# A change to a kernel

A Trainium2 kernel in raw Bass for eight cores. Each change is traced through the code before it is run; then its result is given, and at the end why.

## The inputs

From the reference program:

~~~python
D_MODEL = 1024
BATCH = 16
SEQ = 4096
DEPTH = 1
CHUNK = 128
SG_HEADS = 8
SG_WIDTH = D_MODEL
SG_HEAD_DIM = SG_WIDTH // SG_HEADS
CV_WIDTH = D_MODEL
CV_K = 31
FFN_DIM = 2816
FFN_K = 3
EPS = 1e-6
IN_COLS = 2 * SG_WIDTH + 2 * CV_WIDTH + 2 * D_MODEL
def setup_inputs(seed: int = 0) -> dict:
    key = jax.random.key(seed)
    ks = jax.random.split(key, 20)
    f32 = jnp.float32
    L, D = DEPTH, D_MODEL
    def nrm(k, shape, scale):
        return jax.random.normal(k, shape, f32) * scale
    return {
        "x": jax.random.normal(ks[0], (BATCH, SEQ, D), f32),
        "norm1_g": 1.0 + nrm(ks[1], (L, D), 0.02),
        "w_in": nrm(ks[2], (L, D, IN_COLS), D ** -0.5),
        "sg_ln_g": 1.0 + nrm(ks[3], (L, SG_WIDTH), 0.02),
        "sg_ln_b": nrm(ks[4], (L, SG_WIDTH), 0.02),
        "sg_w": nrm(ks[5], (L, SG_HEADS, CHUNK, CHUNK), CHUNK ** -0.5),
        "sg_b": 1.0 + nrm(ks[6], (L, SG_HEADS, CHUNK), 0.1),
        "w_a_out": nrm(ks[7], (L, SG_WIDTH, D), SG_WIDTH ** -0.5),
        "cv_dw_w": nrm(ks[8], (L, CV_K, CV_WIDTH), CV_K ** -0.5),
        "cv_dw_b": nrm(ks[9], (L, CV_WIDTH), 0.02),
        "cv_ln_g": 1.0 + nrm(ks[10], (L, CV_WIDTH), 0.02),
        "cv_ln_b": nrm(ks[11], (L, CV_WIDTH), 0.02),
        "w_b_out": nrm(ks[12], (L, CV_WIDTH, D), CV_WIDTH ** -0.5),
        "w_o": nrm(ks[13], (L, D, D), D ** -0.5),
        "norm2_g": 1.0 + nrm(ks[14], (L, D), 0.02),
        "w_up": nrm(ks[15], (L, D, 2 * FFN_DIM), D ** -0.5),
        "ffn_dw_w": nrm(ks[16], (L, FFN_K, FFN_DIM), FFN_K ** -0.5),
        "ffn_dw_b": nrm(ks[17], (L, FFN_DIM), 0.02),
        "w_down": nrm(ks[18], (L, FFN_DIM, D), FFN_DIM ** -0.5),
        "final_g": 1.0 + nrm(ks[19], (D,), 0.02),
    }
~~~

## The kernel

This version passes the check below. Parts that the changes do not touch are left out, as marked.

~~~python
import numpy as np
from contextlib import ExitStack
import concourse.bass as bass
import concourse.mybir as mybir
from concourse.bass_utils import run_bass_kernel_spmd
F32 = mybir.dt.float32
BF16 = mybir.dt.bfloat16
AF = mybir.ActivationFunctionType
ALU = mybir.AluOpType
D = 1024
SEQ = 4096
NSEQ = 2
T = 512
NT = SEQ // T
NK = NSEQ * NT
# ... lines 16 to 21 left out
OUT = 98
NWQ = 42
NWIN = NSEQ * NWQ
HGR = OUT * (NWQ - 1) + 128
# ... lines 26 to 28 left out
GLEN = 128 * D + 256
# ... lines 30 to 44 left out
class Banks:
    def __init__(self):
        self.at = {}
        self.fills = [0] * 8
        self.turn = 0
    def rotate(self, key, nbank):
        b = self.turn % nbank
        self.turn = (b + 1) % nbank
        self.put(key, b)
# ... lines 54 to 78 stand in the diff
            for n in CONV_IN.get(16 * k + s, ()):
                P.rotate(("cv", n), 8)
        for hd in range(8):
            P.rotate(("u", k, hd), 8)
            if hd >= 2:
                P.rotate(("mix", k, hd - 2), 8)
            for n in CONV_IN.get(16 * k + 8 + hd, ()):
                P.rotate(("cv", n), 8)
        for hd in range(6, 8):
            P.rotate(("mix", k, hd), 8)
    for k in range(NK):
        for ob in range(8):
            P.rotate(("ga", k, ob), 6)
            P.rotate(("gb", k, ob), 6)
            P.rotate(("ya", k, ob), 6)
            if k == 0 and ob < 2:
                for j in (2 * ob, 2 * ob + 1):
                    P.put(("cbt", 0, j, 0), 6)
# ... lines 97 to 105 stand in the diff
            if k + 1 < NK and idx in WO_CBT:
                P.put(("cbt", k + 1, WO_CBT[idx], 0), 6)
                P.put(("cbt", k + 1, WO_CBT[idx], 1), 7)
    for k in range(NK):
        for fb in range(NFB):
# ... lines 111 to 119 stand in the diff
NRING = 9
UP_LAST = {}
for _c in range(5):
    UP_LAST[2 * _c] = ("gB", 4 * _c + 3)
    UP_LAST[2 * _c + 1] = ("val", 4 * _c + 3)
UP_LAST[10] = ("val", NFB - 1)
# ... lines 126 to 128 left out
    at = {}
# ... lines 130 to 144 left out
    return at
def build_nc():
    nc = bass.Bass("TRN2", target_bir_lowering=False)
    dt_in = lambda name, shape: nc.dram_tensor(name, shape, F32, kind="ExternalInput")
    x_d = dt_in("x", [NSEQ, SEQ, D])
    wm = dt_in("wm", [18, 128, 8 * T])
# ... lines 151 to 157 stand in the diff
    nTs = nc.dram_tensor("nTs", [NK, 128, 8 * T], BF16, kind="Internal")
    yaps = nc.dram_tensor("yaps", [NK, 128, 8 * T], BF16, kind="Internal")
    hgs = nc.dram_tensor("hgs", [NSEQ, HGR, D], BF16, kind="Internal")
    tapb = nc.dram_tensor("tapb", [128, GLEN // 128], BF16, kind="Internal")
    cvs = nc.dram_tensor("cvs", [8, OUT, NWIN, 128], F32, kind="Internal")
    hs = nc.dram_tensor("hs", [NSEQ, SEQ, D], F32, kind="Internal")
    n2s = nc.dram_tensor("n2s", [NSEQ, D, SEQ + 2], BF16, kind="Internal")
    wcb = nc.dram_tensor("wcb", [10, 128, 8 * T], BF16, kind="Internal")
    wupb = nc.dram_tensor("wupb", [11, 128, 8 * T], BF16, kind="Internal")
    wdnb = nc.dram_tensor("wdnb", [2, 128, NFB * T], BF16, kind="Internal")
    P = plan_banks()
    R = plan_ring()
    SB0 = 16512
    with ExitStack() as es:
        def at(name, shape, off, dt=F32):
# ... lines 173 to 179 stand in the diff
        ss = at("ss", [128, 8], 1280); ms = at("ms", [128, 8], 1312); rstd = at("rstd", [128, 8], 1344)
        bst = at("bst", [128, 4, 2, 6], 1376); mv = at("mv", [128, 4, 2], 1568)
        vr = at("vr", [128, 4], 1600); vrs = at("vrs", [128, 4], 1632)
        bst2 = at("bst2", [128, 4, 2, 6], 1664); mv2 = at("mv2", [128, 4, 2], 1856)
        vr2 = at("vr2", [128, 4], 1888); vrs2 = at("vrs2", [128, 4], 1920)
        xt = [at("xt%d" % i, [128, 6, NWIN], 12288 + 1024 * i, BF16) for i in range(4)]
        wsT = at("wsT", [128, D], 2048, BF16)
        Bh = at("Bh", [128, 8, 128], 4096)
# ... lines 188 to 193 stand in the diff
        junk1 = at("junk1", [128, D], 65536, BF16)
        xa = [at("xa%d" % i, [128, 4, D], 100352 + 16384 * i) for i in range(2)]
        wag = [at("wag%d" % i, [128, 8, T], 133120 + 8192 * i, BF16) for i in range(4)]
        zer = at("zer", [128, D], 174080, BF16)
        vbuf = [at("vbuf%d" % i, [128, D], 32768 + 4096 * i) for i in range(2)]
        vhat = at("vhat", [128, 4096], 40960, BF16)
        yapo = at("yapo", [128, 8, T], 49152, BF16)
        ut = [at("ut%d" % i, [128, T], 57344 + 2048 * i) for i in range(3)]
        t1 = [at("t1_%d" % i, [128, T], 63488 + 2048 * i) for i in range(2)]
# ... lines 203 to 209 left out
        xc = at("xc", [128, 4, D], 40960)
        merged = at("merged", [128, 8, T], 57344, BF16)
        n2r = at("n2r", [128, 4096], 65536, BF16)
        n2T = at("n2T", [128, 8, T], 73728, BF16)
        gat = [at("gat%d" % i, [128, T], 90112 + 2048 * i) for i in range(2)]
        gbt = [at("gbt%d" % i, [128, T], 94208 + 2048 * i) for i in range(2)]
        junk2 = at("junk2", [128, D], 98304, BF16)
        cvo = at("cvo", [128, 4, D], 174080)
        cboT = at("cboT", [128, 8, T], 190464, BF16)
        b_rep = at("b_rep", [128, D], 198656)
        cbr = [at("cbr%d" % i, [128, D], 202752 + 2048 * i, BF16) for i in range(2)]
        mat = [at("mat%d" % i, [128, T], 206848 + 2048 * i) for i in range(2)]
        ring = [at("ring%d" % i, [128, 8, T], 100352 + 8192 * i, BF16) for i in range(NRING)]
        n2w = [at("n2w%d" % i, [128, 8, N2W + 2], 174080 + 8256 * i, BF16) for i in range(2)]
        fin = at("fin", [128, 4, D], 190592)
        xd = [at("xd%d" % i, [128, 4, D], (16384, 57344)[i]) for i in range(2)]
        act = at("act", [128, NFB * T], 32768, BF16)
        junk3 = at("junk3", [128, D], 55296, BF16)
# ... lines 228 to 240 stand in the diff
        wuv_ld = [sem("wuv_ld%d" % i) for i in range(4)]
        wc_ld = [sem("wc_ld%d" % i) for i in range(10)]
        vec_ld = sem("vec_ld")
        sgb_ld = sem("sgb_ld")
        rep_ld = sem("rep_ld")
        brp_ld = sem("brp_ld")
# ... lines 247 to 250 left out
        nt_st = [sem("nt_st%d" % i) for i in range(2)]
# ... lines 252 to 262 left out
        prep = [sem("prep%d" % i) for i in range(8)]
        r_ld = [sem("r_ld%d" % i) for i in range(NRING)]
        n2_ld = [sem("n2_ld%d" % i) for i in range(2)]
        xd_ld = [sem("xd_ld%d" % i) for i in range(2)]
        out_st = sem("out_st")
        cst_ok = sem("cst_ok")
# ... lines 269 to 276 stand in the diff
        vg_ok = sem("vg_ok")
        vbs_ok = sem("vbs_ok"); vmv_ok = sem("vmv_ok")
        vst_ok = sem("vst_ok")
        vrs_ok = sem("vrs_ok")
        vh_ok = sem("vh_ok")
        ug_ok = sem("ug_ok")
# ... lines 283 to 297 left out
        ns2_d = sem("ns2_d"); ns2_a = sem("ns2_a")
        n2_a = sem("n2_a")
# ... lines 300 to 309 left out
        def rep_row(r):
            return bass.AP(reps_d, r * D, [[0, 128], [1, D]])
# ... lines 312 to 316 left out
                    t = T * i + 128 * j + 127 - p
                    w, m = divmod(t, OUT)
                    n = min(m + 1, 128 - p)
                    yield p, n, j, ((OUT - 1 - m) * NWIN + q * NWQ + w) * 128
                    p += n
        CVO_N = [len(list(cvo_pieces(k))) for k in range(NK)]
# ... lines 323 to 328 stand in the diff
            e.dma_start(out=Bh[:].rearrange("p h i -> p (h i)"), in_=rep_row(4)).then_inc(sgb_ld, 16)
# ... lines 330 to 337 stand in the diff
                e.dma_start(out=nT[k % 2][:].rearrange("p b t -> p (b t)"), in_=nTs.ap()[k]).then_inc(nt_ld[k % 2], 16)
            def load_wc(i):
                e.wait_ge(prep[i % 8], 16 * (i // 8 + 1))
                e.dma_start(out=wc[i][:].rearrange("p b c -> p (b c)"), in_=wcb.ap()[i]).then_inc(wc_ld[i], 16)
            def load_xw(c, q):
                src = bass.AP(hgs, q * HGR * D + c * 128, [[D, 128], [OUT * D, NWQ], [1, 128]])
                e.dma_start(out=xw[c % 2][:, q * NWQ:(q + 1) * NWQ, :], in_=src).then_inc(xw_ld[c % 2], 16)
# ... lines 345 to 352 stand in the diff
            b, u = P[("a", NK - 2, 7)]
            e.wait_ge(full[b], u)
            load_nT(0, 0)
            def load_yapc(k):
                e.wait_ge(ya_st, 16 * (k + 1))
                e.dma_start(out=yapc[:].rearrange("p b t -> p (b t)"), in_=yaps.ap()[k]).then_inc(ya_ld, 16)
# ... lines 359 to 370 left out
            for k in range(NK):
                for s in range(16):
                    for n in CONV_IN.get(16 * k + s, ()):
# ... lines 374 to 385 left out
                if k == 13:
                    e.wait_ge(cv_st, 16 * 8)
                    load_cvo(e, 0)
                    e.dma_start(out=b_rep[:], in_=rep_row(2)).then_inc(brp_ld, 16)
                    e.dma_start(out=g_rep[:], in_=rep_row(1)).then_inc(brp_ld, 16)
# ... lines 391 to 399 left out
                if k == 13:
# ... lines 401 to 403 left out
                    e.dma_start(out=fg_rep[:], in_=rep_row(3)).then_inc(fg_ld, 16)
# ... lines 405 to 411 left out
            for k in range(NK - 1):
# ... lines 413 to 423 left out
                e.wait_ge(ns2_d, 2 * (k + 1))
                e.wait_ge(ns2_a, 2 * (k + 1))
                e.wait_ge(h_st, 16 * (k + 1))
                e.dma_start(out=xc[:], in_=rows_of(x_d, q, i)).then_inc(xc_ld, 16)
            def load_n2w(k):
# ... lines 429 to 431 left out
                src = n2s.ap()[q].rearrange("(cb p) t -> p cb t", p=128)[:, :, i * T:i * T + N2W]
                e.dma_start(out=n2w[k % 2][:, :, 0:N2W], in_=src).then_inc(n2_ld[k % 2], 16)
# ... lines 434 to 479 left out
                        load_ring(("dn", k, half, part))
            e.wait_ge(out_st, 16 * (NK + 3))
        def load_cvo(e, k):
            for p, n, j, off in cvo_pieces(k):
                src = bass.AP(cvs, off, [[NWIN * 128, n], [OUT * NWIN * 128, 8], [1, 128]])
                e.dma_start(out=cvo[p:p + n, j, :].rearrange("p (c d) -> p c d", c=8), in_=src).then_inc(cvo_ld, 16)
# ... lines 486 to 498 stand in the diff
            for i, blk in ((0, G), (1, A)):
                e.dma_start(out=flat(wag[i]), in_=wm.ap()[blk]).then_inc(wag_ld[i], 16)
            def rms_pow(c0, cnt, n, done):
# ... lines 502 to 509 stand in the diff
                if i >= 8:
                    e.wait_ge(prep[i % 8], 16 * (i // 8))
                e.dma_start(out=wcb.ap()[i], in_=wm.ap()[WC[i]]).then_inc(prep[i % 8], 16)
            rms_pow(0, ms_ok, 1, rs_ok)
            e.wait_ge(wag_ld[1], 16)
            for i, blk in ((2, G + 1), (3, A + 1)):
# ... lines 516 to 518 left out
            for k in range(NK):
                q, i = TILES[k]
                if k == 0:
                    rms_pow(0, ms_ok, 2, rs_ok)
# ... lines 523 to 537 left out
                if k + 2 < NK:
                    rms_pow(0, ms_ok, k + 3, rs_ok)
# ... lines 540 to 542 left out
            def yap(k, hd):
# ... lines 544 to 551 left out
                e.tensor_tensor(out=yapo[:, hd, :], in0=t1[hd % 2][:], in1=ut[hd % 3][:], op=ALU.mult).then_inc(yap_ok, 1)
# ... lines 553 to 555 left out
            for k in range(NK):
                for s in range(16):
# ... lines 558 to 565 left out
                    for n in CONV_IN.get(16 * k + s, ()):
# ... lines 567 to 582 left out
            def store_n2(k):
                q, i = TILES[k]
                e.wait_ge(n2_a, 8 * (k + 1))
                dst = n2s.ap()[q].rearrange("(cb p) t -> p cb t", p=128)[:, :, 1 + i * T:1 + (i + 1) * T]
                e.dma_start(out=dst, in_=n2T[:]).then_inc(n2_st, 16)
# ... lines 588 to 608 left out
                    e.dma_start(out=rows_of(out_d, q, i), in_=fin[:]).then_inc(out_st, 16)
                else:
                    for j in range(4):
                        e.wait_ge(fin_ok, 4 * k + j + 1)
                        e.dma_start(out=out_d.ap()[q, i * T + 128 * j:i * T + 128 * (j + 1), :], in_=fin[:, j, :]).then_inc(out_st, 16)
        def act_program(e):
            def square1(k, j):
# ... lines 616 to 643 stand in the diff
                    b, u = P[("g", k, s)]
                    e.wait_ge(full[b], u)
                    if n >= 4:
                        e.wait_ge(hg_ok, n - 3)
                    e.activation(out=sg[n % 4][:], in_=pbs[b][:], func=AF.Sigmoid).then_inc(sig_ok, 1)
                    if k == 0 and 2 <= s <= 3:
                        if s == 2:
                            e.wait_ge(x_ld[1], 16)
# ... lines 652 to 660 stand in the diff
                        square1(k + 2, s - 4)
            def store_yap(k):
                e.wait_ge(yap_ok, 8 * (k + 1))
                e.dma_start(out=yaps.ap()[k], in_=yapo[:].rearrange("p b t -> p (b t)")).then_inc(ya_st, 16)
            def turn(slot):
                for n in CONV_IN.get(slot, ()):
# ... lines 667 to 672 left out
                    e.activation(out=xt[n % 4][:, 0:nch, :], in_=xw[c % 2][:, :, ch:ch + nch].rearrange("p w c -> p c w"),
                                 func=AF.Copy).then_inc(xt_ok, 1)
            for k in range(NK):
                for s in range(8):
# ... lines 677 to 682 left out
                    e.activation(out=vbuf[j % 2][:, half * T:(half + 1) * T], in_=pbs[b][:],
# ... lines 684 to 686 left out
                for hd in range(8):
# ... lines 688 to 697 left out
                    e.activation(out=ut[hd % 3][:], in_=pbs[b][:], func=AF.Gelu_apprx_tanh).then_inc(ug_ok, 1)
# ... lines 699 to 704 left out
            def evac_cb(k, j):
# ... lines 706 to 710 left out
                e.activation(out=cboT[:, 0:4, j * 128:(j + 1) * 128], in_=pbs[b][:].rearrange("p (a b) -> p a b", a=4),
                             func=AF.Copy).then_inc(ct_a, 1)
            def square2(k, j):
                e.wait_ge(h_ok, 8 * k + 4 + j + 1)
                if 4 * k + j:
                    e.wait_ge(sq2_ok, 4 * k + j)
                e.activation(out=junk2[:], in_=xc[:, j, :], func=AF.Square, accum_out=ss[:, 4 + j:5 + j]).then_inc(sq2_ok, 1)
# ... lines 718 to 733 stand in the diff
            for k in range(NK):
                for ob in range(8):
                    n = 8 * k + ob
                    b, u = P[("ga", k, ob)]
                    e.wait_ge(full[b], u)
                    if n >= 2:
                        e.wait_ge(ma_ok, n - 1)
                    e.activation(out=gat[ob % 2][:], in_=pbs[b][:], func=AF.Sigmoid).then_inc(ga_ok, 1)
# ... lines 742 to 745 left out
                    e.activation(out=gbt[ob % 2][:], in_=pbs[b][:], func=AF.Sigmoid).then_inc(gb_ok, 1)
                    if k == 0 and ob < 2:
                        evac_cb(0, 2 * ob)
                        evac_cb(0, 2 * ob + 1)
                        if ob == 0:
                            silu(0, 2)
                            silu(0, 3)
# ... lines 753 to 761 stand in the diff
                    evac_cb(k + 1, 0)
                    silu(k + 1, 2)
                    evac_cb(k + 1, 1)
                    silu(k + 1, 3)
                    evac_cb(k + 1, 2)
                    evac_cb(k + 1, 3)
# ... lines 768 to 780 left out
            for k in range(NK):
                for fb in range(NFB):
# ... lines 783 to 790 left out
                        e.wait_ge(mg_ok, 8 * NK)
                    e.activation(out=gs[n % 3][:, 0:HN], in_=pbs[b][:, 0:HN], func=AF.Copy).then_inc(gA_ok, 1)
                    b, u = P[("gB", k, fb)]
                    e.wait_ge(full[b], u)
                    e.activation(out=gs[n % 3][:, HN:N2W], in_=pbs[b][:, 0:HN], func=AF.Copy).then_inc(gB_ok, 1)
                    if fb >= 1:
# ... lines 797 to 805 stand in the diff
            for j in range(4):
                square3(NK - 1, j)
        def dve_program(e):
            def meansq(c0, cnt, n, done):
# ... lines 810 to 837 stand in the diff
                    half, j = divmod(s, 4)
                    b, u = P[("a", k, s)]
                    e.wait_ge(full[b], u)
                    e.wait_ge(sig_ok, n + 1)
                    if s == 0 and k >= 2:
                        e.wait_ge(hg_st[k % 2], 16 * (k // 2))
                    e.tensor_tensor(out=hgr[k % 2][:, j, half * T:(half + 1) * T], in0=pbs[b][:], in1=sg[n % 4][:],
# ... lines 845 to 854 stand in the diff
                    e.wait_ge(sgb_ld, 16)
                    for hd in range(8):
                        b, u = P[("rows", hd // 4)]
                        e.wait_ge(full[b], u)
                        hh = hd % 4
                        e.scalar_tensor_tensor(out=Bh[:, hd, :], in0=pbs[b][:, hh * 128:(hh + 1) * 128], scalar=sgl_b(hd),
                                               in1=Bh[:, hd, :], op0=ALU.mult, op1=ALU.add).then_inc(bh_ok, 1)
# ... lines 862 to 870 left out
            def ln_b(k, j):
                if k == 0 and j == 0:
                    e.wait_ge(brp_ld, 32)
                e.scalar_tensor_tensor(out=cvo[:, j, :], in0=cvo[:, j, :], scalar=mv2[:, j, 0:1], in1=g_rep[:], op0=ALU.subtract,
                                       op1=ALU.mult).then_inc(ln1_ok, 1)
                e.wait_ge(ln1_ok, 4 * k + j + 1)
                e.wait_ge(lrs_ok, 4 * k + j + 1)
                e.scalar_tensor_tensor(out=cvo[:, j, :], in0=cvo[:, j, :], scalar=vrs2[:, j:j + 1], in1=b_rep[:], op0=ALU.mult,
                                       op1=ALU.add).then_inc(ln2_ok, 1)
            def vhat_row(k, j):
# ... lines 881 to 887 left out
                e.tensor_scalar(out=vhat[:, j * D:(j + 1) * D], in0=vbuf[j % 2][:], scalar1=mv[:, j, 0:1],
                                scalar2=vrs[:, j:j + 1], op0=ALU.subtract, op1=ALU.mult).then_inc(vh_ok, 1)
            def mixed(k, hd):
# ... lines 891 to 898 left out
                e.scalar_tensor_tensor(out=t1[hd % 2][:].rearrange("p (a b) -> p a b", a=4),
                                       in0=pbs[b][:].rearrange("p (a b) -> p a b", a=4), scalar=sgl_g(hd), in1=bh_bc,
                                       op0=ALU.mult, op1=ALU.add).then_inc(t1_ok, 1)
            def conv_out(n):
# ... lines 903 to 910 left out
                e.tensor_tensor(out=stage[0:OUT, :, ch:ch + nch].rearrange("p w c -> p c w"),
                                in0=pbs[b][0:OUT, 0:nch * NWIN].rearrange("p (c w) -> p c w", c=nch),
                                in1=bass.AP(brep, c * 128 + ch, [[D, OUT], [1, nch], [0, NWIN]]),
                                op=ALU.add).then_inc(cv_ok, 1)
            for k in range(NK):
                for s in range(16):
# ... lines 917 to 936 left out
                    for n in CONV_IN.get(16 * k + s, ()):
# ... lines 938 to 940 left out
            def gate_b(k, ob):
# ... lines 942 to 945 left out
                e.tensor_tensor(out=gbt[ob % 2][:], in0=pbs[b][:], in1=gbt[ob % 2][:], op=ALU.mult).then_inc(mb_ok, 1)
# ... lines 947 to 954 left out
            def evac_cb(k, j):
                b, u = P[("cbt", k, j, 1)]
                e.wait_ge(full[b], u)
                if k >= 1 and j == 0:
                    b2, u2 = P[("yb", k - 1, 7)]
                    e.wait_ge(full[b2], u2)
                e.tensor_copy(out=cboT[:, 4:8, j * 128:(j + 1) * 128], in_=pbs[b][:].rearrange("p (a b) -> p a b", a=4)).then_inc(ct_d, 1)
# ... lines 962 to 969 stand in the diff
                for ob in range(8):
                    n = 8 * k + ob
                    b, u = P[("ya", k, ob)]
                    e.wait_ge(full[b], u)
                    e.wait_ge(ga_ok, n + 1)
                    if n >= 2:
                        e.wait_ge(mg_ok, n - 1)
                    e.tensor_tensor(out=mat[ob % 2][:], in0=pbs[b][:], in1=gat[ob % 2][:], op=ALU.mult).then_inc(ma_ok, 1)
# ... lines 978 to 996 left out
                for idx in range(8):
# ... lines 998 to 1000 left out
                    e.tensor_tensor(out=xc[:, j, half * T:(half + 1) * T], in0=pbs[b][:], in1=xc[:, j, half * T:(half + 1) * T],
# ... lines 1002 to 1005 left out
            def final_rows(k, j):
# ... lines 1007 to 1011 left out
                e.scalar_tensor_tensor(out=fin[:, j, :], in0=xd[k % 2][:, j, :], scalar=rstd[:, j:j + 1], in1=fg_rep[:],
                                       op0=ALU.mult, op1=ALU.mult).then_inc(fin_ok, 1)
            def activated(k, fb):
# ... lines 1015 to 1023 left out
                if n == 8:
                    e.wait_ge(h_st, 16 * NK)
                    e.wait_ge(ns2_a, 2 * NK)
                e.tensor_tensor(out=act[:, fb * T:(fb + 1) * T], in0=pbs[b][:], in1=ge[n % 2][:], op=ALU.mult).then_inc(av_ok, 1)
            for k in range(NK):
                for fb in range(NFB):
# ... lines 1030 to 1034 left out
                    e.tensor_scalar(out=c3[:], in0=g3[:, 1:T + 1], scalar1=ftap(fb, 1), scalar2=ftap(fb, 3), op0=ALU.mult,
                                    op1=ALU.add).then_inc(c1_ok, 1)
                    e.wait_ge(c1_ok, 3 * n + 1)
                    e.scalar_tensor_tensor(out=c3[:], in0=g3[:, 0:T], scalar=ftap(fb, 0), in1=c3[:], op0=ALU.mult,
                                           op1=ALU.add).then_inc(c1_ok, 1)
                    e.wait_ge(c1_ok, 3 * n + 2)
                    e.scalar_tensor_tensor(out=c3[:], in0=g3[:, 2:T + 2], scalar=ftap(fb, 2), in1=c3[:], op0=ALU.mult,
# ... lines 1042 to 1054 left out
                for idx in range(8):
# ... lines 1056 to 1058 left out
                    e.tensor_tensor(out=xt[:, j, half * T:(half + 1) * T], in0=pbs[b][:], in1=xt[:, j, half * T:(half + 1) * T],
                                    op=ALU.add).then_inc(o_ok, 1)
            meansq(0, sq3_ok, 4 * NK, ms3_ok)
            for j in range(4):
                final_rows(NK - 1, j)
        freed = {}
# ... lines 1065 to 1073 stand in the diff
                mark(("a", k, s), hg_ok, n)
                mark(("v", k, s), vg_ok, n)
                mark(("u", k, s), ug_ok, n)
                mark(("mix", k, s), t1_ok, n)
                mark(("ga", k, s), ga_ok, n)
                mark(("gb", k, s), gb_ok, n)
                mark(("ya", k, s), ma_ok, n)
                mark(("yb", k, s), mb_ok, n)
                mark(("wo", k, s), h_ok, n)
                mark(("dn", k, s), o_ok, n)
            for j in range(4):
                mark(("cbt", k, j, 0), ct_a, 4 * k + j + 1)
                mark(("cbt", k, j, 1), ct_d, 4 * k + j + 1)
            for fb in range(NFB):
                mark(("gA", k, fb), gA_ok, NFB * k + fb + 1)
                mark(("gB", k, fb), gB_ok, NFB * k + fb + 1)
                mark(("val", k, fb), av_ok, NFB * k + fb + 1)
        for g4 in range(2):
            mark(("rows", g4), bh_ok, 4 * g4 + 4)
        for n in range(NGRP):
            mark(("cv", n), cv_ok, n + 1)
        def pe_program(e):
            def take(key):
                b, u = P[key]
                if u > 1:
# ... lines 1099 to 1124 stand in the diff
                    if k == 0 and j == 0:
                        e.wait_ge(wag_ld[2 * half], 16)
                    group(("g", k, s), lhs, lambda kb: wag[2 * half][:, kb, :])
# ... lines 1128 to 1138 stand in the diff
                        b = take(("rows", g4))
                        e.matmul(pbs[b][:], lhsT=ones[:], rhs=wsT[:, g4 * T:(g4 + 1) * T], start=True, stop=True).then_inc(full[b], 1)
            def conv(slot):
                for n in CONV_IN.get(slot, ()):
                    c, sub, ch, nch = conv_of(n)
                    e.wait_ge(xt_ok, n + 1)
                    if n % 6 == 0:
                        e.wait_ge(tp_ld[sub % 3], 16 * (sub // 3 + 1))
                    b = take(("cv", n))
                    for i in range(nch):
                        lc = ch + i - 32 * (sub % 4)
                        op = e.matmul(pbs[b][:, i * NWIN:(i + 1) * NWIN], lhsT=toep[sub % 3][:, lc * 128:(lc + 1) * 128],
                                      rhs=xt[n % 4][:, i, :], start=True, stop=True)
                    op.then_inc(full[b], 1)
            def mix(k, hd):
                b = take(("mix", k, hd))
                if hd == 0:
                    e.wait_ge(vh_ok, 4 * (k + 1))
                for j in range(4):
                    op = e.matmul(pbs[b][:, j * 128:(j + 1) * 128], lhsT=vhat[:, j * D + hd * 128:j * D + (hd + 1) * 128],
                                  rhs=wsT[:, hd * 128:(hd + 1) * 128], start=True, stop=True)
                op.then_inc(full[b], 1)
            for k in range(NK):
                nt = nT[k % 2]
# ... lines 1163 to 1179 left out
            def cb_T(k, j):
                e.wait_ge(cb_ok, 4 * k + j + 1)
                for hf in range(2):
                    b = take(("cbt", k, j, hf))
                    for i in range(4):
                        kb = 4 * hf + i
                        op = e.matmul(pbs[b][:, i * 128:(i + 1) * 128], lhsT=cbr[j % 2][:, kb * 128:(kb + 1) * 128], rhs=flip[:],
# ... lines 1187 to 1197 left out
            for k in range(NK):
                nt = nT[k % 2]
                e.wait_ge(nt_ld[k % 2], 16 * (NK // 2 + k // 2 + 1))
                for ob in range(8):
# ... lines 1202 to 1206 left out
                    group(("gb", k, ob), col(1, ob), lambda kb: nt[:, kb, :])
                    if ob == 0:
                        e.wait_ge(ya_ld, 16 * (k + 1))
                    group(("ya", k, ob), col(2, ob), lambda kb: yapc[:, kb, :])
                    if k == 0 and ob < 2:
                        cb_T(0, 2 * ob)
# ... lines 1213 to 1223 stand in the diff
                    if k == 0 and j == 0:
                        e.wait_ge(wc_ld[8 + half], 16)
                    b = take(("wo", k, idx))
                    for kb in range(8):
                        if idx == 0:
                            e.wait_ge(mg_ok, 8 * k + kb + 1)
                        op = e.matmul(pbs[b][:], lhsT=merged[:, kb, j * 128:(j + 1) * 128], rhs=wc[8 + half][:, kb, :],
# ... lines 1231 to 1238 left out
            for k in range(NK):
                nw = n2w[k % 2]
                e.wait_ge(n2_ld[k % 2], 16 * (k // 2 + 1))
                for fb in range(NFB):
                    c4, i = divmod(fb, 4)
                    wg = block(("up", k, 2 * c4))
                    gcol = lambda kb: wg[:, kb, i * 128:(i + 1) * 128]
                    group(("gA", k, fb), gcol, lambda kb: nw[:, kb, 0:HN], HN)
                    group(("gB", k, fb), gcol, lambda kb: nw[:, kb, HN:N2W], HN)
                    if c4 < 5:
                        wv = block(("up", k, 2 * c4 + 1))
                        vcol = lambda kb: wv[:, kb, i * 128:(i + 1) * 128]
# ... lines 1251 to 1261 stand in the diff
                        for j in range(4):
                            if part == 0:
                                take(("dn", k, 4 * half + j))
                            b, u = P[("dn", k, 4 * half + j)]
                            for kk in range(nkb):
                                fb = kb0 + kk
                                if half == 0 and j == 0:
                                    e.wait_ge(av_ok, NFB * k + fb + 1)
                                op = e.matmul(pbs[b][:], lhsT=act[:, fb * T + j * 128:fb * T + (j + 1) * 128], rhs=ws[:, kk, :],
# ... lines 1271 to 1282 left out
def blocks(w, n):
    return w.reshape(8, 128, n, T).transpose(2, 1, 0, 3).reshape(n, 128, 8 * T)
def kernel(x, norm1_g, w_in, sg_ln_g, sg_ln_b, sg_w, sg_b, w_a_out, cv_dw_w, cv_dw_b,
           cv_ln_g, cv_ln_b, w_b_out, w_o, norm2_g, w_up, ffn_dw_w, ffn_dw_b, w_down, final_g):
    n = 8
    f = lambda a: np.ascontiguousarray(np.asarray(a, dtype=np.float32))
    x = f(x)
    wm = np.concatenate([blocks(f(w_in)[0], 12), blocks(f(w_a_out)[0], 2), blocks(f(w_b_out)[0], 2), blocks(f(w_o)[0], 2)])
    wu = f(w_up)[0]
    wg, wv = wu[:, 0:FFN], wu[:, FFN:2 * FFN]
    order = [m[:, c * T:(c + 1) * T] for c in range(5) for m in (wg, wv)] + [wg[:, 5 * T:FFN], wv[:, 5 * T:FFN]]
    wup = blocks(np.concatenate(order, axis=1), 11)
    wdn = f(w_down)[0].reshape(NFB, 128, 2, T).transpose(2, 1, 0, 3).reshape(2, 128, NFB * T)
# ... lines 1296 to 1302 stand in the diff
    shared = dict(wm=f(wm), wup=f(wup), wdn=f(wdn), cols=f(cols), reps=f(reps), sgwT=f(sgwT),
                  taps=taps.reshape(128, GLEN // 128))
    if "nc" not in _NC_CACHE:
        _NC_CACHE["nc"] = build_nc()
    nc = _NC_CACHE["nc"]
    in_maps = [dict(shared, x=x[NSEQ * c:NSEQ * (c + 1)]) for c in range(n)]
    res = run_bass_kernel_spmd(nc, in_maps, core_ids=list(range(n)))
    return np.concatenate([np.asarray(r["out"]) for r in res.results], axis=0).astype(np.float32)
~~~

## The check

Each version is built for the chip and then run in the instruction-level simulator with its race detector on. The run must end, and the outputs must be finite and agree with the reference within bounds. A version can fail by a data race, a semaphore race, a deadlock, NaN or inf, wrong values, a read of memory that it has not written, or a refusal by the build. The simulator fills memory that was never written with NaN and refuses most reads of bytes that still belong to an earlier tile.

## Change 1, to the kernel above

~~~diff
--- before.py
+++ after.py
@@ -54,25 +54,16 @@
     def put(self, key, b):
         self.fills[b] += 1
         self.at[key] = (b, self.fills[b])
-T1_FIRST = {5: (0, 1, 2), 6: (3, 4, 5), 7: (6, 7)}
-T1_LATER = {3: (0, 1), 4: (2, 3), 5: (4, 5), 6: (6, 7)}
-def t1_after(k, s):
-    return (T1_LATER if k else T1_FIRST).get(s, ())
 WO_CBT = {0: 0, 2: 1, 4: 2, 6: 3}
 def plan_banks():
     P = Banks()
-    for kb in range(8):
-        P.put(("t1", 0, kb), 6 + kb % 2)
     for k in range(NK):
         for s in range(8):
-            P.rotate(("g", k, s), 6)
-            P.rotate(("a", k, s), 6)
-            if k + 1 < NK:
-                for kb in t1_after(k, s):
-                    P.put(("t1", k + 1, kb), 6 + kb % 2)
+            P.rotate(("g", k, s), 8)
+            P.rotate(("a", k, s), 8)
         if k == 1:
             for g4 in range(2):
-                P.rotate(("rows", g4), 6)
+                P.rotate(("rows", g4), 8)
     for k in range(NK):
         for s in range(8):
             P.rotate(("v", k, s), 8)
@@ -97,9 +88,6 @@
                     P.put(("cbt", 0, j, 1), 7)
             if ob >= 1:
                 P.rotate(("yb", k, ob - 1), 6)
-            if k >= 1 and 3 <= ob <= 6:
-                for kb in (2 * ob - 6, 2 * ob - 5):
-                    P.put(("t2", k - 1, kb), 6 + kb % 2)
         P.rotate(("yb", k, 7), 6)
         for idx in range(8):
             P.rotate(("wo", k, idx), 6)
@@ -111,9 +99,6 @@
             P.rotate(("gA", k, fb), 8)
             P.rotate(("gB", k, fb), 8)
             P.rotate(("val", k, fb), 8)
-            if k == 0 and 3 <= fb <= 6:
-                for kb in (2 * fb - 6, 2 * fb - 5):
-                    P.rotate(("t2", NK - 1, kb), 8)
         for idx in range(8):
             P.rotate(("dn", k, idx), 8)
     return P.at
@@ -151,7 +136,7 @@
     wup = dt_in("wup", [11, 128, 8 * T])
     wdn = dt_in("wdn", [2, 128, NFB * T])
     cols_d = dt_in("cols", [128, 32 + 4 * NFB])
-    reps_d = dt_in("reps", [5, D])
+    reps_d = dt_in("reps", [6, D])
     sgwT = dt_in("sgwT", [128, D])
     taps = dt_in("taps", [128, GLEN // 128])
     out_d = nc.dram_tensor("out", [NSEQ, SEQ, D], F32, kind="ExternalOutput")
@@ -173,7 +158,7 @@
             return nc.alloc_sbuf_tensor_at(name, shape, dt, offset=SB0 + off)
         def sem(name):
             return es.enter_context(nc.semaphore(name))
-        ident = at("ident", [128, 128], 0, BF16); flip = at("flip", [128, 128], 256, BF16)
+        flip = at("flip", [128, 128], 256, BF16)
         ones = at("ones", [128, 128], 512, BF16)
         cols = at("cols_s", [128, 32 + 4 * NFB], 768)
         mhalf = at("mhalf", [128, 4], 1248)
@@ -188,6 +173,7 @@
         brep = at("brep", [128, D], 8192); fg_rep = at("fg_rep", [128, D], 8192)
         g_rep = at("g_rep", [128, D], 12288)
         nT = [at("nT%d" % i, [128, 8, T], 16384 + 8192 * i, BF16) for i in range(2)]
+        n1rep = at("n1rep", [128, D], 12288)
         n_t = at("n_t", [128, 4096], 32768, BF16)
         hgr = [at("hgr%d" % i, [128, 4, D], 40960 + 8192 * i, BF16) for i in range(2)]
         sg = [at("sg%d" % i, [128, T], 57344 + 2048 * i) for i in range(4)]
@@ -228,13 +214,11 @@
         gs = [at("gs%d" % i, [128, N2W], 81920 + 2080 * i) for i in range(3)]
         c1 = [at("c1_%d" % i, [128, T], 88160 + 2048 * i) for i in range(3)]
         ge = [at("ge%d" % i, [128, T], 94304 + 2048 * i) for i in range(2)]
-        n1_g = lambda kb: cols[:, kb:kb + 1]
         n2_g = lambda kb: cols[:, 8 + kb:9 + kb]
         sgl_g = lambda hd: cols[:, 16 + hd:17 + hd]
         sgl_b = lambda hd: cols[:, 24 + hd:25 + hd]
         ftap = lambda fb, i: cols[:, 32 + 4 * fb + i:33 + 4 * fb + i]
         pbs = [es.enter_context(nc.psum_tensor("pb%d" % i, [128, T], F32)) for i in range(8)]
-        ptrs = [pb.bitcast(BF16) for pb in pbs]
         full = [sem("full%d" % b) for b in range(8)]
         x_ld = [sem("x_ld%d" % i) for i in range(2)]
         wag_ld = [sem("wag_ld%d" % i) for i in range(4)]
@@ -269,8 +253,10 @@
         sq_ok = sem("sq_ok")
         ms_ok = sem("ms_ok")
         rs_ok = sem("rs_ok")
-        ns_d = sem("ns_d"); ns_a = sem("ns_a")
-        nt_d = sem("nt_d"); nt_a = sem("nt_a")
+        ns_d = sem("ns_d")
+        t1_ld = [sem("t1_ld%d" % i) for i in range(2)]
+        n1_ld = sem("n1_ld")
+        t2_ld = sem("t2_ld")
         sig_ok = sem("sig_ok")
         hg_ok = sem("hg_ok")
         bh_ok = sem("bh_ok")
@@ -323,6 +309,7 @@
         CVO_SUM = [16 * sum(CVO_N[:k + 1]) for k in range(NK)]
         def sp_program(e):
             e.dma_start(out=xa[0][:], in_=rows_of(x_d, 0, 0)).then_inc(x_ld[0], 16)
+            e.dma_start(out=n1rep[:], in_=rep_row(5)).then_inc(n1_ld, 16)
             e.dma_start(out=cols[:], in_=cols_d.ap()).then_inc(vec_ld, 16)
             e.wait_ge(wag_ld[0], 16)
             e.dma_start(out=xa[1][:], in_=rows_of(x_d, 0, 1)).then_inc(x_ld[1], 16)
@@ -330,8 +317,7 @@
             e.dma_start(out=brep[:], in_=rep_row(0)).then_inc(rep_ld, 16)
             for k in range(2, NK):
                 q, i = TILES[k]
-                e.wait_ge(ns_d, 2 * (k - 1))
-                e.wait_ge(ns_a, 2 * (k - 1))
+                e.wait_ge(ns_d, 4 * (k - 1))
                 e.dma_start(out=xa[k % 2][:], in_=rows_of(x_d, q, i)).then_inc(x_ld[k % 2], 16)
             def load_nT(k, fill):
                 e.wait_ge(nt_st[k % 2], 16 * (NK // 2))
@@ -345,8 +331,7 @@
             def load_toep(n):
                 e.dma_start(out=toep[n % 3][:], in_=bass.AP(tapb, n * 4096, [[1, 128], [1, 4096]])).then_inc(tp_ld[n % 3], 16)
             e.wait_ge(z_st, 128)
-            e.wait_ge(ns_d, 2 * NK)
-            e.wait_ge(ns_a, 2 * NK)
+            e.wait_ge(ns_d, 4 * NK)
             e.wait_ge(hg_st[0], 16 * (NT // 2))
             e.wait_ge(hg_st[1], 16 * (NT // 2))
             load_xw(0, 0)
@@ -486,13 +471,10 @@
         def pool_program(e):
             flat = lambda t: t[:].rearrange("p b c -> p (b c)")
             e.memset(mhalf[:], -0.5).then_inc(cst_ok, 1)
-            e.memset(ident[:], 0.0).then_inc(cst_ok, 1)
             e.memset(flip[:], 0.0).then_inc(cst_ok, 1)
             e.memset(ones[:], 1.0).then_inc(cst_ok, 1)
             e.memset(zer[:], 0.0).then_inc(cst_ok, 1)
-            e.wait_ge(cst_ok, 5)
-            e.affine_select(out=ident[:], in_=ident[:], pattern=[[-1, 128]], compare_op=ALU.not_equal, fill=1.0,
-                            base=0, channel_multiplier=1).then_inc(cst_ok, 1)
+            e.wait_ge(cst_ok, 4)
             e.affine_select(out=flip[:], in_=flip[:], pattern=[[1, 128]], compare_op=ALU.not_equal, fill=1.0,
                             base=-127, channel_multiplier=1).then_inc(cst_ok, 1)
             e.wait_ge(x_ld[0], 16)
@@ -502,8 +484,7 @@
                 e.wait_ge(cnt, n)
                 e.tensor_tensor(out=rstd[:, c0:c0 + 4], in0=ms[:, c0:c0 + 4], in1=mhalf[:], op=ALU.pow).then_inc(done, 1)
             def store_nT(k):
-                e.wait_ge(nt_d, 4 * (k + 1))
-                e.wait_ge(nt_a, 4 * (k + 1))
+                e.wait_ge(t1_ld[k % 2], 64 * (k // 2 + 1))
                 e.dma_start(out=nTs.ap()[k], in_=nT[k % 2][:].rearrange("p b t -> p (b t)")).then_inc(nt_st[k % 2], 16)
             WC = (GA, GB, YA, YB, GA + 1, GB + 1, YA + 1, YB + 1, WO, WO + 1)
             def cast_wc(i):
@@ -616,28 +597,19 @@
                 if 4 * k + j:
                     e.wait_ge(sq_ok, 4 * k + j)
                 e.activation(out=junk1[:], in_=xa[k % 2][:, j, :], func=AF.Square, accum_out=ss[:, j:j + 1]).then_inc(sq_ok, 1)
-            def scale1(k):
-                e.wait_ge(rs_ok, k + 1)
-                if k >= 1:
-                    b, u = P[("t1", k - 1, 7)]
-                    e.wait_ge(full[b], u)
-                for j in (1, 3):
-                    e.activation(out=n_t[:, j * D:(j + 1) * D], in_=xa[k % 2][:, j, :], func=AF.Copy,
-                                 scale=rstd[:, j:j + 1]).then_inc(ns_a, 1)
-            def evac1(k, kbs):
-                for kb in kbs:
-                    if kb % 2 == 0:
-                        b, u = P[("t1", k, kb)]
-                        e.wait_ge(full[b], u)
-                        if kb == 0 and k >= 2:
-                            e.wait_ge(nt_st[k % 2], 16 * (k // 2))
-                        e.activation(out=nT[k % 2][:, kb, :], in_=ptrs[b][:, 0:T], func=AF.Copy, scale=n1_g(kb)).then_inc(nt_a, 1)
+            def turn1(k, j):
+                e.wait_ge(ns_d, 4 * k + j + 1)
+                if j == 0 and k >= 2:
+                    e.wait_ge(nt_st[k % 2], 16 * (k // 2))
+                    b, u = P[("a", k - 2, 7)]
+                    e.wait_ge(full[b], u)
+                e.dma_start_transpose(out=nT[k % 2][:, :, j * 128:(j + 1) * 128],
+                                      in_=n_t[:, j * D:(j + 1) * D]).then_inc(t1_ld[k % 2], 16)
             e.wait_ge(x_ld[0], 16)
             for j in range(4):
                 square1(0, j)
-            scale1(0)
-            e.wait_ge(vec_ld, 16)
-            evac1(0, range(8))
+            for j in range(4):
+                turn1(0, j)
             for k in range(NK):
                 for s in range(8):
                     n = 8 * k + s
@@ -652,9 +624,12 @@
                         square1(1, 2 * s - 4)
                         square1(1, 2 * s - 3)
                     if k + 1 < NK:
-                        if s == (0 if k else 4):
-                            scale1(k + 1)
-                        evac1(k + 1, t1_after(k, s))
+                        if k == 0 and s >= 5:
+                            turn1(1, s - 5)
+                        if k >= 1 and 1 <= s <= 4:
+                            turn1(k + 1, s - 1)
+                    if k == 0 and s == 7:
+                        turn1(1, 3)
                     if k + 2 < NK and s >= 4:
                         if s == 4:
                             e.wait_ge(x_ld[k % 2], 16 * ((k + 2) // 2 + 1))
@@ -718,16 +693,21 @@
             def scale2(k, j):
                 e.wait_ge(rs2_ok, k + 1)
                 if k >= 1:
-                    b, u = P[("t2", k - 1, 7)]
-                    e.wait_ge(full[b], u)
+                    e.wait_ge(t2_ld, 64 * k)
                 e.activation(out=n2r[:, j * D:(j + 1) * D], in_=xc[:, j, :], func=AF.Copy,
                              scale=rstd[:, 4 + j:5 + j]).then_inc(ns2_a, 1)
-            def evac2(k, kb):
-                b, u = P[("t2", k, kb)]
-                e.wait_ge(full[b], u)
-                if k >= 1 and kb == 0:
+            def turn2(k):
+                e.wait_ge(ns2_d, 2 * (k + 1))
+                e.wait_ge(ns2_a, 2 * (k + 1))
+                if k >= 1:
                     e.wait_ge(n2_st, 16 * k)
-                e.activation(out=n2T[:, kb, :], in_=ptrs[b][:, 0:T], func=AF.Copy, scale=n2_g(kb)).then_inc(n2_a, 1)
+                for j in range(4):
+                    e.dma_start_transpose(out=n2T[:, :, j * 128:(j + 1) * 128],
+                                          in_=n2r[:, j * D:(j + 1) * D]).then_inc(t2_ld, 16)
+            def gain2(k, kb):
+                if kb == 0:
+                    e.wait_ge(t2_ld, 64 * (k + 1))
+                e.activation(out=n2T[:, kb, :], in_=n2T[:, kb, :], func=AF.Copy, scale=n2_g(kb)).then_inc(n2_a, 1)
             silu(0, 0)
             silu(0, 1)
             store_yap(NK - 1)
@@ -753,9 +733,11 @@
                     if k >= 1:
                         if ob < 2:
                             scale2(k - 1, 2 * ob + 1)
-                        if 3 <= ob <= 6:
-                            evac2(k - 1, 2 * ob - 6)
-                            evac2(k - 1, 2 * ob - 5)
+                        if ob == 2:
+                            turn2(k - 1)
+                        if ob >= 4:
+                            gain2(k - 1, 2 * ob - 8)
+                            gain2(k - 1, 2 * ob - 7)
                 if k + 1 < NK:
                     silu(k + 1, 0)
                     silu(k + 1, 1)
@@ -797,9 +779,11 @@
                         gelu_gate(n - 1)
                     if k == 0 and fb < 2:
                         scale2(NK - 1, 2 * fb + 1)
-                    if k == 0 and 3 <= fb <= 6:
-                        evac2(NK - 1, 2 * fb - 6)
-                        evac2(NK - 1, 2 * fb - 5)
+                    if k == 0 and fb == 2:
+                        turn2(NK - 1)
+                    if k == 0 and 6 <= fb <= 9:
+                        gain2(NK - 1, 2 * fb - 12)
+                        gain2(NK - 1, 2 * fb - 11)
                     if k >= 1 and 3 <= fb <= 6:
                         square3(k - 1, fb - 3)
                 gelu_gate(NFB * k + NFB - 1)
@@ -810,28 +794,19 @@
                 e.wait_ge(cnt, n)
                 e.tensor_scalar(out=ms[:, c0:c0 + 4], in0=ss[:, c0:c0 + 4], scalar1=1.0 / D, scalar2=EPS, op0=ALU.mult,
                                 op1=ALU.add).then_inc(done, 1)
-            def scale1(k):
-                e.wait_ge(rs_ok, k + 1)
-                if k >= 1:
-                    b, u = P[("t1", k - 1, 7)]
-                    e.wait_ge(full[b], u)
-                for j in (0, 2):
-                    e.tensor_scalar(out=n_t[:, j * D:(j + 1) * D], in0=xa[k % 2][:, j, :], scalar1=rstd[:, j:j + 1],
-                                    scalar2=None, op0=ALU.mult).then_inc(ns_d, 1)
-            def evac1(k, kbs):
-                for kb in kbs:
-                    if kb % 2 == 1:
-                        b, u = P[("t1", k, kb)]
-                        e.wait_ge(full[b], u)
-                        if kb == 1 and k >= 2:
-                            e.wait_ge(nt_st[k % 2], 16 * (k // 2))
-                        e.tensor_scalar(out=nT[k % 2][:, kb, :], in0=ptrs[b][:, 0:T], scalar1=n1_g(kb), scalar2=None,
-                                        op0=ALU.mult).then_inc(nt_d, 1)
+            def row1(k, j):
+                if j == 0:
+                    e.wait_ge(rs_ok, k + 1)
+                    if k >= 1:
+                        e.wait_ge(t1_ld[(k - 1) % 2], 64 * ((k - 1) // 2 + 1))
+                e.scalar_tensor_tensor(out=n_t[:, j * D:(j + 1) * D], in0=xa[k % 2][:, j, :], scalar=rstd[:, j:j + 1],
+                                       in1=n1rep[:], op0=ALU.mult, op1=ALU.mult).then_inc(ns_d, 1)
             meansq(0, sq_ok, 4, ms_ok)
             e.wait_ge(x_ld[0], 16)
-            scale1(0)
+            e.wait_ge(n1_ld, 16)
+            for j in range(4):
+                row1(0, j)
             e.wait_ge(vec_ld, 16)
-            evac1(0, range(8))
             for k in range(NK):
                 for s in range(8):
                     n = 8 * k + s
@@ -845,10 +820,8 @@
                                     op=ALU.mult).then_inc(hg_ok, 1)
                     if k == 0 and s == 3:
                         meansq(0, sq_ok, 8, ms_ok)
-                    if k + 1 < NK:
-                        if s == (0 if k else 4):
-                            scale1(k + 1)
-                        evac1(k + 1, t1_after(k, s))
+                    if k + 1 < NK and 0 <= s - (0 if k else 4) < 4:
+                        row1(k + 1, s - (0 if k else 4))
                     if k + 2 < NK and s == 7:
                         meansq(0, sq_ok, 4 * (k + 3), ms_ok)
                 if k == 1:
@@ -962,8 +935,7 @@
             def scale2(k, j):
                 e.wait_ge(rs2_ok, k + 1)
                 if k >= 1:
-                    b, u = P[("t2", k - 1, 7)]
-                    e.wait_ge(full[b], u)
+                    e.wait_ge(t2_ld, 64 * k)
                 e.tensor_scalar(out=n2r[:, j * D:(j + 1) * D], in0=xc[:, j, :], scalar1=rstd[:, 4 + j:5 + j],
                                 scalar2=None, op0=ALU.mult).then_inc(ns2_d, 1)
             for k in range(NK):
@@ -1065,9 +1037,6 @@
         def mark(key, s, v):
             freed[P[key]] = (s, v)
         for k in range(NK):
-            for kb in range(8):
-                mark(("t1", k, kb), (nt_a, nt_d)[kb % 2], 4 * k + kb // 2 + 1)
-                mark(("t2", k, kb), n2_a, 8 * k + kb + 1)
             for s in range(8):
                 n = 8 * k + s + 1
                 mark(("g", k, s), sig_ok, n)
@@ -1099,26 +1068,15 @@
                     s, v = freed[(b, u - 1)]
                     e.wait_ge(s, v)
                 return b
-            def rows_T(tag, k, kbs, src):
-                for kb in kbs:
-                    b = take((tag, k, kb))
-                    for j in range(4):
-                        op = e.transpose(out=ptrs[b][:, j * 128:(j + 1) * 128],
-                                         in_=src[:, j * D + kb * 128:j * D + (kb + 1) * 128], identity=ident[:])
-                    op.then_inc(full[b], 1)
             def group(key, lhs, rhs, n=T):
                 b = take(key)
                 for kb in range(8):
                     op = e.matmul(pbs[b][:, 0:n], lhsT=lhs(kb), rhs=rhs(kb), start=(kb == 0), stop=(kb == 7))
                 op.then_inc(full[b], 1)
-            e.wait_ge(cst_ok, 7)
-            e.wait_ge(ns_d, 2)
-            e.wait_ge(ns_a, 2)
-            rows_T("t1", 0, range(8), n_t)
+            e.wait_ge(cst_ok, 5)
             for k in range(NK):
                 nt = nT[k % 2]
-                e.wait_ge(nt_d, 4 * (k + 1))
-                e.wait_ge(nt_a, 4 * (k + 1))
+                e.wait_ge(t1_ld[k % 2], 64 * (k // 2 + 1))
                 for s in range(8):
                     half, j = divmod(s, 4)
                     lhs = lambda kb: nt[:, kb, j * 128:(j + 1) * 128]
@@ -1128,11 +1086,6 @@
                     if k == 0 and j == 0:
                         e.wait_ge(wag_ld[2 * half + 1], 16)
                     group(("a", k, s), lhs, lambda kb: wag[2 * half + 1][:, kb, :])
-                    if k + 1 < NK and t1_after(k, s):
-                        if 0 in t1_after(k, s):
-                            e.wait_ge(ns_d, 2 * (k + 2))
-                            e.wait_ge(ns_a, 2 * (k + 2))
-                        rows_T("t1", k + 1, t1_after(k, s), n_t)
                 if k == 1:
                     e.wait_ge(ws_ld, 16)
                     for g4 in range(2):
@@ -1213,11 +1166,6 @@
                         cb_T(0, 2 * ob + 1)
                     if ob >= 1:
                         yb(k, ob - 1)
-                    if k >= 1 and 3 <= ob <= 6:
-                        if ob == 3:
-                            e.wait_ge(ns2_d, 2 * k)
-                            e.wait_ge(ns2_a, 2 * k)
-                        rows_T("t2", k - 1, (2 * ob - 6, 2 * ob - 5), n2r)
                 yb(k, 7)
                 for idx in range(8):
                     half, j = divmod(idx, 4)
@@ -1251,11 +1199,6 @@
                     else:
                         vcol = lambda kb: wg[:, kb, 256 + i * 128:256 + (i + 1) * 128]
                     group(("val", k, fb), vcol, lambda kb: nw[:, kb, 1:T + 1])
-                    if k == 0 and 3 <= fb <= 6:
-                        if fb == 3:
-                            e.wait_ge(ns2_d, 2 * NK)
-                            e.wait_ge(ns2_a, 2 * NK)
-                        rows_T("t2", NK - 1, (2 * fb - 6, 2 * fb - 5), n2r)
                 for half in range(2):
                     for part, (kb0, nkb) in enumerate(DNP):
                         ws = block(("dn", k, half, part))
@@ -1296,7 +1239,7 @@
     col = lambda a: f(a).reshape(8, 128).T
     ft = np.concatenate([f(ffn_dw_w)[0], f(ffn_dw_b)], axis=0).reshape(4, NFB, 128).transpose(2, 1, 0).reshape(128, 4 * NFB)
     cols = np.concatenate([col(norm1_g), col(norm2_g), col(sg_ln_g), col(sg_ln_b), ft], axis=1)
-    reps = np.stack([f(cv_dw_b).reshape(D), f(cv_ln_g).reshape(D), f(cv_ln_b).reshape(D), f(final_g), f(sg_b).reshape(D)])
+    reps = np.stack([f(cv_dw_b).reshape(D), f(cv_ln_g).reshape(D), f(cv_ln_b).reshape(D), f(final_g), f(sg_b).reshape(D), f(norm1_g).reshape(D)])
     sgwT = f(sg_w)[0].transpose(2, 0, 1).reshape(128, D)
     taps = np.zeros(GLEN, np.float32)
     taps[0:128 * D].reshape(D, 128)[:, OUT - 1:OUT + 30] = f(cv_dw_w)[0].T
~~~

### Trace

1. Hunks in diff order.
- Plan: the t1/t2 fills on banks 6 and 7 go; g, a and rows rotate over 8 banks.
- `reps_d` grows to 6 rows.
- `ident` goes; `n1rep` (4096 B) appears at 12288.
- `ns_a`, `nt_d`, `nt_a` go; `t1_ld[2]`, `n1_ld`, `t2_ld` arrive.
- SP: loads n1rep; the `ns_d` counts become 4 per tile.
- Pool: cst_ok totals 5; store_nT waits on t1_ld.
- ACT: scale1/evac1 become `turn1`; evac2 becomes `turn2` plus `gain2`.
- DVE: scale1/evac1 become `row1`.
- PE: transposes go; waits on cst_ok 5 and t1_ld.
- Host: row 5 is norm1_g.

2. Bank plan. PE fills g, a for s=0..7, then rows after k=1, which is the plan's order. The first eight fills take banks 0..7 and g(0,4) has u=2 on bank 0, freed by sig_ok 1. Every remaining key has a `mark`: g by sig_ok, a by hg_ok, rows by bh_ok. Banks 6 and 7 in the gate phase hold only cbt, marked by ct_a and ct_d. No gap in `freed[(b, u - 1)]`.

3. n1rep bytes 12288..16383 coincide with xt0..3 and g_rep. Can xt be written before the last row1 reads n1rep? ACT writes xt in the conv phase, and ACT itself ran turn1(15,3), which waits `ns_d, 4 * k + j + 1` = 64. All 64 row1 have ended by then. The first read follows `e.wait_ge(n1_ld, 16)`. Row 5 exists both in `reps_d` [6, D] and in the host stack (6 rows of 1024).

4. row1 operands: fp32 xa, a [128,1] fp32 scalar, fp32 n1rep, bf16 output, all in SBUF at partition 0. One vector instruction with two tensors in one quadrant is legal. `vec_ld` is dropped on ACT; the later reader is gain2's `n2_g`. DVE waits vec_ld before any hg_ok increment, and ACT waits hg_ok ≥ 1 at n=4, so the load is ordered.

5. cst_ok. Four memsets, wait 4, one affine_select: total 5. PE waits 5 and uses flip and ones; mhalf and zer are covered by Pool's own wait of 4. Met exactly.

6. Phase 1, first tiles. DVE row1(0,0..3) waits rs_ok 1, makes ns_d 1..4. ACT turn1(0,j) waits 1..4 and each transpose adds 16 to t1_ld[0]; PE and Pool wait 64. A total of 64 needs all four, so sharing one semaphore among transfers in flight hides nothing here. For k=0, row1(1,0..3) sits at s=4..7, and ACT turns at s=5, 6, 7 and again 7. turn1(1,3) waits ns_d 8, and DVE reaches it after hg(0,7), which needs sig_ok 8, already issued by ACT earlier in s=7. No cycle. square1(2,0) at s=4 waits x_ld[0]=32, and SP reloads after ns_d 4.

7. Middle tile k=5. Row1(6,j) runs at s=0..3, its first waiting rs_ok 7 and t1_ld[1] ≥ 192 (tile 5). ACT turn1(6,j) at s=1..4 waits ns_d 25..28; j=0 also nt_st[0] ≥ 48 (tiles 0, 2, 4 stored) and full of a(4,7). So nT[0] has no reader left. n_t is rewritten only after the preceding tile's 64. The Pool lines placing store_nT are left out; the old wait for the same nt_st count stood at s=3 of the same tile, and Pool's tile-wide hg store could not have ended by s=3 either.

8. Can a later increment reach a semaphore while an older wait is pending? t1_ld[0] for tile 6 rises only after a(4,7) is full (PE past its wait), nt_st 48 (Pool past its wait), and row1(6) follows row1(5) (DVE past its wait). Ordered.

9. xa reuse: SP waits only `ns_d, 4 * (k - 1)`. ACT also reads xa in square1, but row1 needs rs_ok, which needs ms_ok, which needs sq_ok. rstd rewrite: Pool's pow follows meansq, which waits sq_ok from squares that ACT issues after turn1(k+1,3) (or, for k=0, the last of them), having waited ns_d. Covered. n_t to vbuf: PE waited t1_ld for tile 15 before phase 2, and ACT's vbuf writes follow full of v.

10. Gate phase. turn2(k-1) at ob=2 waits ns2_d, ns2_a = 2k and n2_st 16(k-1). DVE's scale2 call lines are left out; if they sit at ob ≤ 2, DVE needs only sigmoids that ACT issued before turn2. n2r is rewritten after t2_ld 64k. gain2 at ob 4..7 covers kb 0..7; kb 0 waits t2_ld 64k (argument k-1), and the rest follow on ACT. In-place ACT copy uses identical input and output. store_n2 still sees 8 n2_a per tile, and turn2 waits for its store before overwriting n2T.

11. Phase 4 tail. turn2(15) at fb=2; gain2 at fb 6..9: 2·6−12=0 to 2·9−11=7. ACT at fb=9 needs ring blocks 0..5, within the nine ring slots. xd[1] (57344..73727) overlaps n2r at 65536; the wait guarding its load is left out. A wait on n2_a or n2_st would cover turn2, since both follow t2_ld 1024.

12. Transpose legality. bf16 is 2 bytes, 128 partitions, destination in SBUF with 256-byte runs at 256-byte offsets, issued from ACT: the Trainium skill's constraints for the DMA transpose (HWDGE, 2-byte, multiple of 16, 32-byte alignment) hold. All transposes come from one stream, ACT, so the skill's warning about two transposing streams does not apply. Meaning needed: out[p, kb, t] = in[t, kb·128+p]; 1024 transposed rows fold into [128, 8, 128], and the count 128·1024 matches. The Trainium skill does not say how the three-dimensional output folds; the natural order gives the needed layout.

13. Weighing: no printed line gives a certain fault. The riskiest access is the transpose into nT, closed by `e.wait_ge(t1_ld[k % 2], 64 * (k // 2 + 1))` for readers and by the nt_st and full waits for its overwrite. Residual risks are the builder's reading of the 3-D output and the unseen xd[1] guard. The forecast is that it should pass.

Verdict before the run: it passes the check (chance of passing: 75 in 100).

### Result

The version failed with a data race.

~~~text
RaceCondition: Single-core race (core 0)
WRITE(ss_47) without proper synchronization with prior op READ(ss_47) which is DVE instruction #10, but this WRITE is only synchronized with DVE instructions through #6.
Prior Instruction I-8761 : DVE TensorScalarPtr out=[dt.float32@ms_48_set:[[8, 128], [1, 4]]] in=[dt.float32@ss_47_set:[[8, 128], [1, 4]], 0.0009765625, 0.000001] op0=AluOpType.mult reverse0=False op1=AluOpType.add reverse1=False apply_transpose=False is_tensor_scalar_addr=False is_scalar_tensor_tensor=False is_tensor_tensor_scan=False negate_second_output=False  update:S[ms_ok]++1
Current Instruction I-2380 : ACT Activation out=[dt.bfloat16@junk1_77_set:[[1024, 128], [1, 1024]], dt.float32@ss_47_set:[[8, 128], [1, 1]]] in=[dt.float32@xa0_78_set:[[4096, 128], [1, 1024]], 0, 1, 0] func=ActivationFunctionType.Square  update:S[sq_ok]++1
~~~

## Trying a fix

The message sets ACT's `square1` write of `ss`, reading xa0, against DVE #10's read. DVE issues `meansq` (#1), `row1(0, 0..3)` (#2 to #5), four `hg_ok` products (#6 to #9), then the `meansq` at k=0, s=3: #10. At s=4 ACT waits `hg_ok` 1, which is #6, and `x_ld[0]` 32, whose reload follows `ns_d` 4 (#5), then runs `square1(2, 0)` over `ss[:, 0:1]`. The old `scale1(1)` at s=4 waited `rs_ok` 2, behind that `meansq`; the change removed it, and `turn1(1, 0)` comes at s=5. ACT needs `ms_ok` k + 2 before the squares of tile k + 2. The s == 4 branch supplies it once per tile. For k >= 1, `turn1(k + 1, ...)` already orders this through `ns_d`.

~~~diff
--- before.py
+++ after.py
@@ -633,4 +633,5 @@
                     if k + 2 < NK and s >= 4:
                         if s == 4:
+                            e.wait_ge(ms_ok, k + 2)
                             e.wait_ge(x_ld[k % 2], 16 * ((k + 2) // 2 + 1))
                         square1(k + 2, s - 4)
~~~

`ms_ok` 2 is the increment of DVE #10, so the write of `ss` follows its read. No cycle arises: that `meansq` needs `sq_ok` 8 and `sig_ok` 4, both issued by ACT before s=4. Later tiles reach k + 2 at s=7 of the preceding tile. No bytes or counts change. What remains is a second fault that the first hid, chiefly the transpose's output layout or a left-out guard of `xd[1]`; both seem less likely than a pass. Chance of passing: 77 in 100.

The patched version passed the check.

The run confirms that `e.wait_ge(ms_ok, k + 2)` cures the race; the patched version was not run on a chip. Only k=0 needs the wait; for k >= 1 it is already met through `turn1`. At k=0 the wait holds `square1(2, 0)`, and what ACT issues after it, until tile 1's `meansq` has read `ss`; in the old kernel the `rs_ok` wait of `scale1(1)` held them at least as long. A wait on `rs_ok` 2 at the same place would restore the old order. No part of the change is undone.

## Why change 1 failed

The rule comes from the message: a write to `ss` needs a wait that covers another engine's earlier read of it. Before the change, ACT inherited that cover from a wait that `scale1` carried for `rstd`. Unordered, a tile's first sum of squares could be overwritten on a chip before it is read: the Trainium skill's architecture page calls unsynchronised concurrent access a real hazard. Bad values on a chip: not run.

The trace in hindsight. Step 9 stopped short. It says the squares are ones "that ACT issues after turn1(k+1,3) (or, for k=0, the last of them), having waited ns_d. Covered." That holds for `rstd`: the next `meansq` waits for the last square, which follows `turn1(1, 3)`. The step never tested the rewriting of `ss`, where each square is itself the write and the first one counts. For k=0 the printed code sets `if k == 0 and s >= 5:` before the turns against `if k + 2 < NK and s >= 4:` before the squares. Step 6 had even placed `square1(2,0)` at s=4. Step 13's "no printed line gives a certain fault" is therefore false.

Listing the waits lost with ACT's `scale1` would have shown the gap at k=0. For k >= 1 the order holds, since all four turns stand before the first square.

The two residual risks of step 13, the 3-D transpose output and the xd[1] guard, are both in the patched version, which passed, so neither failed the check.

To carry over. When a change moves work off an engine, or to a later place in its program, list the waits that work carried and find, for each later read or write on that engine, which of them had ordered it after another engine's access to the same bytes; check the first trip separately where its schedule differs from later trips.
